# A change to a kernel

A Trainium2 kernel in raw Bass. Each change is traced through the code before it is run; then its result is given, and at the end why.

## The inputs

From the reference program:

~~~python
D_MODEL = 1024
BATCH = 1
SEQ = 256
DEPTH = 1
CHUNK = 64
HEAD_DIM = 64
N_HEADS_SB = 4
N_HEADS_CH = 8
CONV_CH = 256
CONV_WIDTH = 3
N_PREV_CHUNKS = 8
BAND = (N_PREV_CHUNKS + 1) * CHUNK
REL_CLIP = 128
Q_BLOCK = 128
D_SB = N_HEADS_SB * HEAD_DIM
D_CH = N_HEADS_CH * HEAD_DIM
D_MIX = D_SB + D_CH + CONV_CH
D_IN = 3 * D_SB + 3 * D_CH + 3 * CONV_CH
N_OUT_GROUPS = D_MIX // HEAD_DIM
D_FF = ((8 * D_MODEL // 3 + 255) // 256) * 256
EPS = 1e-6
GMLP_WIDTH = 768
GMLP_GROUPS = 4
GMLP_GROUP_DIM = GMLP_WIDTH // GMLP_GROUPS
GMLP_CHUNK = 128
HEADS_PER_GROUP = 4
DILATED_GROUPS = ((128, 1), (512, 4), (2048, 16))
N_ATTN_GROUPS = 3
N_ATTN_HEADS = N_ATTN_GROUPS * HEADS_PER_GROUP
ATTN_WIDTH = N_ATTN_HEADS * HEAD_DIM
ATTN_OUT_WIDTH = HEADS_PER_GROUP * HEAD_DIM
ATTN_BLOCK = 128
ROPE_THETA = 500000.0
ROT_DIM = HEAD_DIM // 4
N_BRANCHES = 2
IN_WIDTH = 2 * GMLP_WIDTH + 3 * ATTN_WIDTH + N_BRANCHES * D_MODEL
D_FF_2 = 2816
_drawn_inputs = setup_inputs
def setup_inputs(seed=0):
    out = dict(first_inputs(seed))
    for name, value in second_inputs(seed + 1).items():
        if name != "x":
            out[name + "_2"] = value
    return out
def setup_inputs(seed=0):
    import zlib
    import numpy as np
    out = dict(_drawn_inputs(seed))
    spreads = {}
    factors = {'q_norm_w': 4.219,
     'k_norm_w': 5.337,
     'out_norm_w': 3.388,
     'ffn_norm_w': 4.665,
     'mix_norm_g_2': 7.198,
     'gmlp_norm_g_2': 27.676,
     'ffn_norm_g_2': 16.537,
     'conv_b_2': 47.222,
     'final_norm_g_2': 8.111,
     'b_spatial_2': 3.419}
    for name, (base, spread) in spreads.items():
        noise = np.random.default_rng([zlib.crc32(name.encode()), seed]).standard_normal(out[name].shape)
        drawn = base * np.exp(spread * noise) if base else spread * noise
        out[name] = __import__('jax').numpy.asarray(drawn.astype(out[name].dtype))
    for name, factor in factors.items():
        out[name] = (out[name] * factor).astype(out[name].dtype)
    return out
~~~

## The kernel

This version passes the check below. Parts that the changes do not touch are left out, as marked.

~~~python
import concourse.bass as bass
from concourse import mybir
import numpy as np
F32 = mybir.dt.float32
F32R = mybir.dt.float32r
I32 = mybir.dt.int32
ALU = mybir.AluOpType
ACT = mybir.ActivationFunctionType
AX = mybir.AxisListType
D = 1024
FF = 2816
NF = FF // 128
# ... lines 13 to 35 left out
TURNS = {8: -1.6105975943630455, 16: 2.3772461169130457, 24: -0.8939688666801969}
def split_angle(v):
    hi = round(TURNS[v] * 1024) / 1024
# ... lines 39 to 104 left out
    def done(self, *name):
        self.count += 1
        self.also(*name)
        return self.sem, 1
    def also(self, *name):
        assert not name or self.value.setdefault(name, self.count) == self.count, name
    def of(self, *name):
        return self.sem, self.value[name] if self.counted else 0
    def now(self):
        return self.sem, self.count
# ... lines 115 to 117 left out
    def wait_ge(self, sem, value):
        if self.had.get(sem.name, 0) < value:
            self.had[sem.name] = value
            self.engine.wait_ge(sem, value)
class Count:
    def then_inc(self, sem, value):
        return self
    def wait_ge(self, sem, value):
        return self
# ... lines 127 to 131 left out
def flat(ap):
    return ap.rearrange("p a b -> p (a b)")
# ... lines 134 to 167 left out
def two_block_program(nc, T, out):
    def at(off, name, shape, dt=F32):
        return nc.alloc_sbuf_tensor_at(name, shape, dt, offset=off)
    class Arena:
        def __init__(self, lo, hi=229360):
            self.lo, self.hi = lo, hi
        def __call__(self, name, shape, dt=F32):
# ... lines 175 to 180 left out
            assert self.lo <= self.hi, (name, self.lo, self.hi)
            return at(off, name, shape, dt)
# ... lines 183 to 193 left out
    xsq = at((M.lo + 511) // 512 * 512, "xsq", [128, KT, 256])
# ... lines 195 to 201 left out
    first = at(xb_at, "first", [128, KT, XT + 512])
    last = at(xa_at, "last", [128, D])
    junk = at(xa_at + 4096, "junk", [128, D])
# ... lines 205 to 210 left out
    N = Arena(phase)
    qa_at = N.lo
    qa = N("qa", [128, 2, 512])
    va = N("va", [128, 2, 256])
    qb_at = N.lo
    qb = N("qb", [128, 2, 512])
    kb_at = N.lo
    kb = N("kb", [128, 2, 512])
    vb = N("vb", [128, 2, 512])
# ... lines 220 to 225 stand in the diff
    sbmask = N("sbmask", [128, 3, 128])
    tri_r = N("tri_r", [128, 128], F32R)
    negs_r = N("negs_r", [128, 128], F32R)
    dgr = N("dgr", [128, 2, 128])
    rbc_at = N.lo
    rbc = N("rbc", [128, 256])
    r2bc = N("r2bc", [128, 256])
# ... lines 233 to 242 stand in the diff
    sb_hl, cv_hl = [[at(o + 2048 * j, f"sq{p}{o}", [128, 512], F32R) for j, p in enumerate("hl")]
                    for o in (qa_at, qta_at)]
    cvf = at(rbc_at, "cvf", [128, 512])
    st = N("st", [128, 4, 16])
    hst = N("hst", [128, 2, 2, 16])
    qkg = N("qkg", [128, 1])
    nmx = N("nmx", [128, 16])
    den = N("den", [128, 16])
    rden = N("rden", [128, 16])
    cva = at(qb_at, "cva", [128, 2, 256])
    cvh = at(qb_at + 2048, "cvh", [128, 2, 256])
    cvy = at(kb_at, "cvy", [128, 2, 256])
# ... lines 255 to 272 left out
    both = [at(xa_at + 2048 * i, f"both{i}", [128, 2, 256]) for i in range(2)]
    turned = [at(xa_at + 4096 + 2048 * i, f"turned{i}", [128, 2, 256]) for i in range(2)]
    kept = at(xa_at + 8192, "kept", [128, 2, 256])
    circle = at(xa_at + 10240, "circle", [128, 2, 256])
    spare = at(xa_at, "spare", [128, 2, 768])
    N = Arena(C.lo)
    qt = N("qt", [128, 6, 256])
    kt = N("kt", [128, 6, 256])
    angles = at((N.lo + 511) // 512 * 512, "angles", [128, 2, 2, 128])
# ... lines 282 to 289 left out
    N.lo = max(N.lo, K.lo)
# ... lines 291 to 299 left out
    pb = [nc.alloc_psum_tensor(f"bank{i}", [128, 512], F32) for i in range(8)]
# ... lines 301 to 306 left out
    s_vec, s_x, s_bias, s_ws, s_bb, s_pos = [semaphore(n) for n in ("vec", "x", "bias", "ws", "bb", "pos")]
# ... lines 308 to 315 left out
    def sync(e):
# ... lines 317 to 333 left out
        e.dma_start(bias[:, :, :], T["bias"]).then_inc(s_bias, 16)
# ... lines 335 to 351 left out
        for hf in range(2):
# ... lines 353 to 362 left out
    def tensor(e):
        w = Waits(e)
        def mm(o, l, r, start, stop):
            return e.matmul(o, l, r, start=start, stop=stop)
# ... lines 367 to 372 left out
        def token_unit(u, width, k0, ts, xh, xl, banks, parity=False):
            h, l = whi[u % NH], wlo[u % NH]
            for t in ts:
                rows = slice(t, 256, 2) if parity else slice(t * 128, t * 128 + 128)
# ... lines 377 to 388 left out
        def feature_pair(u, banks, x, second_free):
# ... lines 390 to 395 left out
            mm(pb[banks[1]][:, :], h2[:, 0:128], flat(x[:, 0, :, :]), True, False)
            for k in range(KT):
                m = mm(pb[banks[0]][:, 0:256], l[:, k * 128:k * 128 + 128], x[:, k, 0, :], False, k == KT - 1)
            m.then_inc(*pe.done("free", u))
            for k in range(KT):
                mm(pb[banks[1]][:, 0:256], l2[:, k * 128:k * 128 + 128], x[:, k, 0, :], False, False)
            for k in range(1, KT):
                m = mm(pb[banks[1]][:, :], h2[:, k * 128:k * 128 + 128], flat(x[:, k, :, :]), False, k == KT - 1)
# ... lines 404 to 408 left out
        for _ in range(WARM):
            mm(pb[6][:, 0:128], ones[:, :], ones[:, :], True, True)
        for k in range(KT):
            u, i = k // 2, k % 2
            h, l = whi[u][:, half_cols(i)], wlo[u][:, half_cols(i)]
            w.wait_ge(*act.of("hi", u, i))
            for t in range(2):
                mm(pb[t][:, :], xa_h[:, k, t * 128:t * 128 + 128], h, k == 0, False)
            w.wait_ge(*dve.of("xlo", k))
            for t in range(2):
                mm(pb[t][:, :], xa_l[:, k, t * 128:t * 128 + 128], h, False, False)
            w.wait_ge(*dve.of("lo", u, i))
            for t in range(2):
                m = mm(pb[t][:, :], xa_h[:, k, t * 128:t * 128 + 128], l, False, k == KT - 1)
            if i == 1:
                m.then_inc(*pe.done("free", u))
        def group_1(i, n):
            width = GROUPS_1[i][1]
            banks = (2 * (i % 2), 2 * (i % 2) + 1)
            u = GROUP_1[i] + n
            w.wait_ge(*dve.of("lo", u))
            for t in range(2):
                if i >= 2 and n == 0:
                    w.wait_ge(*act.of("group", i - 2, t))
                m = token_unit(u, width, n * (UNIT // width), (t,), xa_h, xa_l, banks)
            m.then_inc(*pe.done("free", u))
# ... lines 435 to 437 left out
            for half_, bank in ((0, 4), (1, 5)):
                for b in range(2):
                    for t in range(2):
                        c, i = b * 256 + t * 128, half_ * 256 + b * 128
                        m = tr(pb[bank][:, c:c + 128], qa[:, t, i:i + 128])
                m.then_inc(*pe.done("sbT", half_))
        def sb_scores(b):
# ... lines 445 to 459 stand in the diff
                mm(o[:, 0:384], tri_r[:, :], hi[:, :], True, False)
                mm(o[:, 128:256], negs_r[:, :], hi[:, 256:384], False, False)
                w.wait_ge(*dve.of("Ll", h))
# ... lines 463 to 483 stand in the diff
                w.wait_ge(*freed(hf))
                for b in range(2):
                    for t in range(2):
                        c, i = b * 256 + t * 128, (2 * hf + b) * 128
                        m = tr(pb[bank][:, c:c + 128], src[:, t, i:i + 128])
                m.then_inc(*pe.done("chT", n, hf))
        group_1(1, 0)
        w.wait_ge(*dve.of("square sum"))
        for t in range(2):
            m = mm(pb[7][:, t:t + 1], xsq[:, 0, t * 128:t * 128 + 128], ones[:, 0:1], True, True)
        m.then_inc(*pe.done("mean"))
        group_1(1, 1)
        group_1(2, 0)
# ... lines 497 to 522 stand in the diff
        ch_transposes(kb, 1, lambda hf: act.of("ch qT", hf))
        def conv_unit(n):
            u, bank = CONV + n, n % 2
            w.wait_ge(*dve.of("lo", u))
            w.wait_ge(*(act.of("group", 4, bank) if n < 2 else dve.of("conv", n - 2)))
            feature_unit(u, bank, xa).then_inc(*pe.done("free", u))
        def ch_score(h):
# ... lines 530 to 534 left out
            else:
                w.wait_ge(*dve.of("ch score", h - 2, 0))
            mm(pb[bank][:, 0:256], q[:, 128:256], k, True, True)
            mm(pb[bank][:, 256:384], q[:, 0:128], k[:, 0:128], True, True).then_inc(*pe.done("ch score", h))
        def ch_probs(h):
            bank, s = 6 + h % 2, wk[h % 4]
            w.wait_ge(*act.of("ch exp", h, 0))
            if h == 0:
                w.wait_ge(*act.of("sb ln"))
            elif h == 1:
                w.wait_ge(*dve.of("sb scaled", 1))
            else:
                w.wait_ge(*act.of("ch pT", h - 2))
            for i, c in enumerate((256, 0, 128)):
                m = tr(pb[bank][:, i * 128:i * 128 + 128], s[:, c:c + 128])
            m.then_inc(*pe.done("ch T", h))
        def ch_out(n):
# ... lines 552 to 556 left out
            for k in range(2):
                for i in range(2):
# ... lines 559 to 561 left out
                    m = mm(o, vb[:, k, h * 64:h * 64 + 64], wk[4 + h % 4][:, 256 * k:256 + 128 * k], k == 0, k == 1)
# ... lines 563 to 637 left out
        for k in range(KT - HOLD):
# ... lines 639 to 642 left out
            for t in range(2):
                for hf in range(2):
                    if k == 0:
                        w.wait_ge(*(act.of("ch pT", 6 + hf) if t else dve.of("ch score", 6 + hf, 0)))
# ... lines 647 to 651 left out
            elif k == 1:
# ... lines 653 to 655 left out
                mm(pb[0][:, :], blk_r[:, :], cv_hl[1][:, :], False, True).then_inc(*pe.done("cv sums"))
# ... lines 657 to 752 left out
        def dl_scores(m):
# ... lines 754 to 757 left out
            for g in range(3):
# ... lines 759 to 762 left out
                for i in range(2):
                    r = slice(64 * i, 64 * i + 64)
                    if g == 0 and m > 0:
                        w.wait_ge(*dve.of("dl score", m - 1, i))
                    x = mm(pb[4 + 2 * i][:, c], qt[r, 2 * g + p, t * 128:t * 128 + 128], kt[r, 2 * g + p, keys], True, True)
                    if g == 2:
                        x.then_inc(*pe.done("dl score", m, i))
# ... lines 770 to 788 left out
        def token_mix_split(c):
            bank = 4 + c // 2
            w.wait_ge(*dve.of("dl score", 3, c // 4))
# ... lines 792 to 796 left out
        def token_mix(i, cs):
            bank = 4 + i
            w.wait_ge(*(act.of("dl pT", 3, 0) if i == 1 else dve.of("dl score", 3, i // 2)))
# ... lines 800 to 896 left out
        for n, (bank, c0, c1) in enumerate(((6, 0, 512), (7, 512, 768), (0, 768, 1024))):
# ... lines 898 to 905 left out
    def scalar(e):
        w = Waits(e)
        ready = {"unit": 4}
        def op(o, i, f, **options):
            return e.activation(o, i, f, **options)
        def copy(o, i, **options):
            return e.activation(o, i, ACT.Copy, **options)
        def hi_to(n):
            for u in range(ready["unit"], min(n, NU - 1) + 1):
                w.wait_ge(*landed(u))
                if u >= NH:
                    w.wait_ge(*pe.of("free", u - NH))
                copy(whi[u % NH][:, :], raw_of(u)).then_inc(*act.done("hi", u))
                ready["unit"] = u + 1
        e.preload_act_table_set("natural_log_exp_and_others")
        for k in range(KT):
            u, i = k // 2, k % 2
            w.wait_ge(s_first[k], 16)
            copy(xa_h[:, k, :], first[:, k, 0:256], scale=first[:, k, 256:257]).then_inc(*act.done("xhi", k))
            copy(whi[u][:, half_cols(i)], first[:, k, XT:XT + 512]).then_inc(*act.done("hi", u, i))
# ... lines 926 to 928 left out
        hi_to(6)
        def group_1(i, dst):
            width = GROUPS_1[i][1]
            if i:
                w.wait_ge(*pool.of("rstd", 0))
            w.wait_ge(*pe.of("free", GROUP_1[i] + width // 128 - 1))
            for t in range(2):
# ... lines 936 to 958 stand in the diff
                if n == 1:
                    w.wait_ge(*dve.of("head sum", 0, t))
                op(sq[t][:, :], x[:, t, :], ACT.Square, scale=0.125).then_inc(*act.done("head square", n, t))
        group_1(0, qa)
        hi_to(10)
        group_1(1, va)
        hi_to(11)
        w.wait_ge(*dve.of("dgr"))
        copy(dgr_h[:, :], flat(dgr[:, :, :])).then_inc(*act.done("dgrh"))
        w.wait_ge(*pe.of("sbT", 0))
        copy(flat(qta[:, :, :]), pb[4][:, :], scale=0.125).then_inc(*act.done("sb qT"))
# ... lines 970 to 995 stand in the diff
            copy(flat(qtb[:, 2 * hf:2 * hf + 2, :]), pb[4 + hf][:, :], scale=qkg[:, 0:1]).then_inc(*act.done("ch qT", hf))
        w.wait_ge(*dve.of("head sum", 1, 0))
        w.wait_ge(*pe.of("sb out", 1))
        op(sq[0][:, :], pb[7][:, :], ACT.Square, scale=0.125).then_inc(*act.done())
        w.wait_ge(*act.now())
        copy(sb_hl[0][:, :], sq[0][:, :]).then_inc(*act.done("sb hi"))
        hi_to(22)
        group_1(4, vb)
        hi_to(23)
        w.wait_ge(*pool.of("eps"))
        w.wait_ge(*pe.of("sb sums"))
        op(sq[0][:, :], pb[6][:, :], ACT.Ln, bias=eps[:, 0:1]).then_inc(*act.done("sb ln"))
        w.wait_ge(*act.now())
        op(sq[0][:, :], sq[0][:, :], ACT.Exp, scale=-0.5).then_inc(*act.done("sb root"))
        def conv(n, o):
# ... lines 1011 to 1013 left out
            copy(o, pb[n % 2][:, 256:512]).then_inc(*act.done("conv", n))
        def ch_exp(h):
            s = wk[h % 4]
            for c, t in ((slice(0, 256), 1), (slice(256, 384), 0)):
                i = h // 4 * 8 + t * 4 + h % 4
                w.wait_ge(*dve.of("ch score", h, t))
                op(s[:, c], s[:, c], ACT.Exp, bias=nmx[:, i:i + 1], scale=-1.0,
                   accum_out=den[:, i:i + 1]).then_inc(*act.done("ch exp", h, t))
        def ch_probs(h):
            w.wait_ge(*pe.of("ch T", h))
            copy(wk[4 + h % 4][:, :], pb[6 + h % 2][:, 0:384]).then_inc(*act.done("ch pT", h))
        def ch_back(n):
            c = slice(n % 2 * 256, n % 2 * 256 + 256)
            w.wait_ge(*pe.of("ch out", n))
            copy(sq[n // 2][:, c], pb[2 + n % 2][:, c]).then_inc(*act.done("ch oT", n))
        def ch_square(g):
            w.wait_ge(*dve.of("ch y", g))
            op(sq[g][:, :], yt[g][:, :], ACT.Square, scale=0.125).then_inc(*act.done("ch square", g))
        def ch_finish(g):
            w.wait_ge(*pe.of("ch yT", g))
            for b in range(2):
                k = 2 + 2 * g + b
                copy(xb_h[:, k, :], pb[2 + g][:, b * 256:b * 256 + 256],
                     scale=vec[:, V_ON + k:V_ON + k + 1]).then_inc(*act.done("y", k))
# ... lines 1038 to 1041 left out
        w.wait_ge(*dve.of("sb scaled", 1))
        copy(xb_h[:, 0:2, :], yt[0][:, :].rearrange("p (k t) -> p k t", k=2)).then_inc(*act.done("y", 0))
# ... lines 1044 to 1073 left out
        op(cvf[:, :], flat(cvy[:, :, :]), ACT.Square, scale=0.125).then_inc(*act.done())
        w.wait_ge(*act.now())
        copy(cv_hl[0][:, :], cvf[:, :]).then_inc(*act.done("cv hi"))
# ... lines 1077 to 1080 left out
        op(cvf[:, :], pb[0][:, :], ACT.Ln, bias=eps[:, 0:1]).then_inc(*act.done("cv ln"))
        w.wait_ge(*act.now())
        op(cvf[:, :], cvf[:, :], ACT.Exp, scale=-0.5).then_inc(*act.done("cv root"))
        w.wait_ge(*dve.of("cv scaled", 1))
        copy(xb_h[:, 6:8, :], cvy[:, :, :]).then_inc(*act.done("y", 6))
# ... lines 1086 to 1102 left out
        def norm(s, u0, dst):
# ... lines 1104 to 1110 left out
            copy(xn[:, 0:512], xn[:, 0:512], scale=rstd[:, 1:2]).then_inc(*act.done("xn", s))
# ... lines 1112 to 1114 left out
        def ffn(n, base):
            g = gated[n]
            def high(f):
# ... lines 1118 to 1120 left out
                copy(g.hh[f % 6][:, :], g.hx[f % 2][:, :]).then_inc(*act.done("hh", n, f))
# ... lines 1122 to 1126 left out
            def gated_1(f):
# ... lines 1128 to 1130 left out
                else:
                    op(g.ga[f % 2][:, :], g.gr[f % 2][:, :], ACT.Identity, scale=vec[:, V_C2 + 3 * f + 2:V_C2 + 3 * f + 3],
                       bias=vec[:, V_CB + f:V_CB + f + 1]).then_inc(*act.done("tap", n, f))
# ... lines 1134 to 1139 left out
            copy(g.ux[0][:, :], pb[0][:, :]).then_inc(*act.done("ux", n, 0))
            hi_to(base + 8)
            w.wait_ge(*pe.of("free", base + 3))
            copy(g.ux[1][:, :], pb[1][:, :]).then_inc(*act.done("ux", n, 1))
            for what, f, u in ffn_plan(base):
# ... lines 1145 to 1165 left out
                if f == 0:
                    for i in range(2):
                        w.wait_ge(*pe.of("upT", n, i))
                        copy(flat(g.uf[:, 2 * i:2 * i + 2, :]), pb[i][:, :]).then_inc(*act.done("uf", n, i))
                w.wait_ge(*pe.of("free", u))
                copy(g.gr[f % 2][:, :], pb[bank][:, 256:512]).then_inc(*act.done("gate", n, f))
                if what == "gu":
# ... lines 1173 to 1177 left out
                    copy(g.hx[f % 2][:, :], pb[bank + 1][:, 256:512]).then_inc(*act.done("up", n, f))
# ... lines 1179 to 1187 left out
        def dl_exp(m):
            for i in range(2):
                s, n = sc[i][:, :], 2 * m + i
                w.wait_ge(*dve.of("dl score", m, i))
                op(s, s, ACT.Exp, bias=dmin[:, n:n + 1], scale=-1.0,
                   accum_out=dden[:, n:n + 1]).then_inc(*act.done("dl exp", m, i))
        def dl_probs(m):
# ... lines 1195 to 1197 left out
            copy(pt[0][:, :], pb[5][:, :]).then_inc(*act.done("dl pT", m, 0))
        def u_high(c):
            w.wait_ge(*pe.of("free", U_2 + c))
            copy(uT[:, c, :], pb[c % 3][:, 256:512]).then_inc(*act.done("u", c))
        def qk_high(j, h):
# ... lines 1203 to 1206 left out
            copy(both[j % 2][:, h, :], pb[qk_banks(j)[h]][:, 256:512], **scaled).then_inc(*act.done("qk", j, h))
# ... lines 1208 to 1211 left out
        def token_high(i):
            w.wait_ge(*dve.of("token", i))
            copy(xa_h[:, 2 * i:2 * i + 2, :], yy[i][:, :].rearrange("p (k t) -> p k t", k=2)).then_inc(*act.done("token", i))
        hi_to(105)
        w.wait_ge(*pe.of("circle"))
        copy(flat(circle[:, :, :]), pb[4][:, :]).then_inc(*act.done("circle"))
        hi_to(106)
        w.wait_ge(*pe.of("free", GROUP_2[0] + 3))
        for t in range(2):
            copy(vtok[:, t, 0:256], pb[t][:, 0:256]).then_inc(*act.done())
# ... lines 1222 to 1259 left out
        copy(xa_h[:, 6:8, :].rearrange("p k (i a) -> p k i a", a=2),
             pb[3][:, :].rearrange("p (k a i) -> p k i a", k=2, a=2)).then_inc(*act.done("dl hi"))
# ... lines 1262 to 1270 left out
        for what, d, u in merge_plan():
            if what == "gate":
                for b in range(2):
# ... lines 1274 to 1281 left out
                    copy(sg[d % 4][:, 256 * b:256 * b + 256], pb[b][:, 256:512]).then_inc(*act.done("gate sum", d, b))
                    if (d, b) == (0, 0):
                        token_high(1)
            elif what == "br":
# ... lines 1286 to 1289 left out
                for b in range(2):
                    if d:
                        w.wait_ge(*dve.of("m", d - 1))
                    copy(mt[:, 256 * b:256 * b + 256], pb[2 + b][:, 256:512]).then_inc(*act.done("branch", d, b))
# ... lines 1294 to 1296 left out
                copy(mh[d % 6][:, :], mx[d % 2][:, :]).then_inc(*act.done("mh", d))
# ... lines 1298 to 1302 left out
        for hf in range(2):
            c = half_cols(hf)
            w.wait_ge(*dve.of("res", 4, 0, hf))
            op(junk[:, c], xres[:, 0, c], ACT.Square, scale=1.0 / 32, accum_out=ss[:, hf:hf + 1]).then_inc(*act.done("sq", 4, 0, hf))
        w.wait_ge(*dve.of("end weighted", 0, 1))
        w.wait_ge(*pool.of("rstd", 4, 0))
        for hf in range(2):
            c = half_cols(hf)
            copy(xn[:, c], xn[:, c], scale=rstd[:, 0:1]).then_inc(*act.done("end", 0, hf))
        for n, c in ((0, slice(0, 512)), (1, slice(512, 768))):
            w.wait_ge(*dve.of("res", 4, 1, n))
            op(junk[:, c], xres[:, 1, c], ACT.Square, scale=1.0 / 32, accum_out=ss[:, 2 + n:3 + n]).then_inc(*act.done("sq", 4, 1, n))
        w.wait_ge(*dve.of("end weighted", 1, 2))
        w.wait_ge(*pool.of("rstd", 4, 1))
        copy(last[:, LAST:D], last[:, LAST:D], scale=rstd[:, 1:2]).then_inc(*act.done("end", 1, 1))
# ... lines 1318 to 1320 left out
    def vector(e):
        w = Waits(e)
        ready = {"unit": 4}
        def tt(o, a, b, op):
            return e.tensor_tensor(out=o, in0=a, in1=b, op=op)
# ... lines 1326 to 1329 left out
        def stt(o, a, s, b, op0, op1):
            return e.scalar_tensor_tensor(out=o, in0=a, scalar=s, in1=b, op0=op0, op1=op1)
        def low(o, src, hi):
            return tt(o, src, hi.bitcast(F32), ALU.subtract)
        def low_gain(o, src, gain, hi):
            return stt(o, src, gain, hi.bitcast(F32), ALU.mult, ALU.subtract)
        def lo_to(n):
            for u in range(ready["unit"], min(n, NU - 1) + 1):
                w.wait_ge(*act.of("hi", u))
                low(wlo[u % NH][:, :], raw_of(u), whi[u % NH][:, :]).then_inc(*dve.done("lo", u))
                ready["unit"] = u + 1
        def join(o, bank, copied):
            w.wait_ge(*copied)
            return tt(o, pb[bank][:, 0:256], o, ALU.add)
        e.memset(ones[:, :], 1.0).then_inc(*dve.done("ones"))
        for k in range(KT):
# ... lines 1346 to 1348 left out
            w.wait_ge(*act.of("hi", u, i))
            c = half_cols(i)
            low(wlo[u][:, c], first[:, k, XT:XT + 512], whi[u][:, c]).then_inc(*dve.done("lo", u, i))
        lo_to(4)
        for i in range(2):
            k = 4 * i
            w.wait_ge(*act.of("square", i))
            tt(xsq[:, k:k + 2, :], xsq[:, k:k + 2, :], xsq[:, k + 2:k + 4, :], ALU.add).then_inc(*dve.done())
            w.wait_ge(*dve.now())
            tt(xsq[:, k, :], xsq[:, k, :], xsq[:, k + 1, :], ALU.add).then_inc(*dve.done())
        w.wait_ge(*dve.now())
        tt(xsq[:, 0, :], xsq[:, 0, :], xsq[:, 4, :], ALU.add).then_inc(*dve.done("square sum"))
        lo_to(6)
        w.wait_ge(*pe.of("mean"))
# ... lines 1363 to 1388 stand in the diff
                e.tensor_reduce(hst[:, n, 0, 8 * t:8 * t + 8], by64(sq[t][:, :]), AX.X,
                                ALU.add).then_inc(*dve.done("head sum", n, t))
        def head_scale(n, x):
            w.wait_ge(*pool.of("head root", n))
            for t in range(2):
                tt(by64(x[:, t, :]), by64(x[:, t, :]), over64(hst[:, n, 1, 8 * t:8 * t + 8]),
                   ALU.mult).then_inc(*dve.done("head norm", n, t))
# ... lines 1396 to 1401 left out
            w.wait_ge(*pool.of("ident"))
            ts(dgr[:, t, :], ident[:, :], rstd[:, t:t + 1], -1.0, ALU.mult, ALU.mult).then_inc(
                *(dve.done("dgr") if t else dve.done()))
        lo_to(11)
        w.wait_ge(*act.of("dgrh"))
        low(dgr_l[:, :], flat(dgr[:, :, :]), dgr_h[:, :]).then_inc(*dve.done("dgrl"))
        w.wait_ge(*pe.of("sbT", 1))
# ... lines 1409 to 1428 stand in the diff
        w.wait_ge(*act.of("sb hi"))
        low(sb_hl[1][:, :], sq[0][:, :], sb_hl[0][:, :]).then_inc(*dve.done("sb lo"))
        lo_to(21)
        head_scale(1, kb)
        lo_to(22)
        for hf in range(2):
            w.wait_ge(*pe.of("chT", 1, hf))
            e.tensor_copy(flat(ktb[:, 2 * hf:2 * hf + 2, :]), pb[4 + hf][:, :]).then_inc(*dve.done("ch kT", hf))
        lo_to(23)
        w.wait_ge(*act.of("sb root"))
        for b in range(2):
            c = slice(b * 256, b * 256 + 256)
            stt(yt[0][:, c], pb[7][:, c], vec[:, V_ON + b:V_ON + b + 1], sq[0][:, c], ALU.mult,
                ALU.mult).then_inc(*dve.done("sb scaled", b))
        def conv(n, o):
            join(o, n % 2, act.of("conv", n)).then_inc(*dve.done("conv", n))
        def ch_score(h):
            bank, s = 4 + h % 2, wk[h % 4]
            w.wait_ge(*pool.of("bias"))
            w.wait_ge(*pe.of("ch score", h))
            if h >= 4:
                w.wait_ge(*pe.of("ch T", h - 4))
            for c0, c1, m0, t in ((0, 256, 0, 1), (256, 384, 128, 0)):
                i = (h // 4) * 8 + t * 4 + h % 4
                e.tensor_tensor_reduce(s[:, c0:c1], pb[bank][:, c0:c1], bias[:, h, m0:256], -1.0, BIG, ALU.add, ALU.min,
                                       nmx[:, i:i + 1]).then_inc(*dve.done("ch score", h, t))
        def conv_taps(ft):
# ... lines 1456 to 1458 left out
            tt(h, h, cva[:, ft, :], ALU.mult).then_inc(*dve.done())
            w.wait_ge(*act.of("r2bc"))
            w.wait_ge(*dve.now())
            tt(h, h, r2bc[:, :], ALU.mult).then_inc(*dve.done())
# ... lines 1463 to 1465 left out
            stt(cvy[:, ft, 1:256], cvh[:, ft, 0:255], taps[1], cvy[:, ft, 1:256], ALU.mult, ALU.add).then_inc(*dve.done())
            w.wait_ge(*dve.now())
            stt(cvy[:, ft, 2:256], cvh[:, ft, 0:254], taps[0], cvy[:, ft, 2:256], ALU.mult, ALU.add).then_inc(*dve.done())
            w.wait_ge(*dve.now())
            tt(y, y, rbc[:, :], ALU.mult).then_inc(*dve.done("conv y", ft))
        def conv_gate(ft):
            w.wait_ge(*dve.of("conv", 4 + ft))
            tt(cvy[:, ft, :], cvh[:, ft, :], cvy[:, ft, :], ALU.mult).then_inc(*dve.done("cv out", ft))
        def ch_divide(g):
# ... lines 1475 to 1478 left out
            tt(by64(yt[g][:, :]), by64(pb[3][:, :]), over64(rden[:, 8 * g:8 * g + 8]),
               ALU.mult).then_inc(*dve.done("ch y", g))
        def ch_sums(g):
            w.wait_ge(*act.of("ch square", g))
            e.tensor_reduce(st[:, g, 0:8], by64(sq[g][:, :]), AX.X, ALU.add).then_inc(*dve.done("ch sum", g))
        def ch_scale(g):
            w.wait_ge(*pool.of("ch root", g))
            w.wait_ge(*dve.of("ch y", g))
            tt(by64(yt[g][:, :]), by64(yt[g][:, :]), over64(st[:, g, 8:16]), ALU.mult).then_inc(*dve.done("ch scaled", g))
# ... lines 1488 to 1498 left out
        low(xb_l[:, 0:2, :], yt[0][:, :].rearrange("p (k t) -> p k t", k=2), xb_h[:, 0:2, :]).then_inc(*dve.done("y", 0))
# ... lines 1500 to 1523 left out
        w.wait_ge(*act.of("cv hi"))
        low(cv_hl[1][:, :], cvf[:, :], cv_hl[0][:, :]).then_inc(*dve.done("cv lo"))
# ... lines 1526 to 1535 left out
        low(xb_l[:, 6:8, :], cvy[:, :, :], xb_h[:, 6:8, :]).then_inc(*dve.done("y", 6))
# ... lines 1537 to 1539 left out
        def residual(s, t):
            for hf in range(2):
                c = half_cols(hf)
                w.wait_ge(*pe.of("acc", s, t, hf))
                tt(xres[:, t, c], pb[4 + 2 * t + hf][:, :], xres[:, t, c], ALU.add).then_inc(*dve.done("res", s, t, hf))
        def weigh(s, t, hf, gain):
            c = half_cols(hf)
            stt(xn[:, c], xres[:, t, c], rstd[:, t:t + 1], gain[:, c], ALU.mult, ALU.mult).then_inc(*dve.done("norm", s, t, hf))
# ... lines 1548 to 1553 left out
        def norm(s, u0, slot, landed_rows, dst):
# ... lines 1555 to 1569 left out
            tt(xn[:, 0:512], xres[:, 1, 0:512], gain[:, 0:512], ALU.mult).then_inc(*dve.done("weighted", s))
# ... lines 1571 to 1575 left out
        def ffn(n, base):
            g = gated[n]
            def tap(f):
                if n == 2:
# ... lines 1580 to 1582 left out
                    stt(ga[:, 1:256], gr[:, 0:255], taps[1], ga[:, 1:256], ALU.mult, ALU.add).then_inc(*dve.done())
                    w.wait_ge(*dve.now())
                    stt(ga[:, 2:256], gr[:, 0:254], taps[0], ga[:, 2:256], ALU.mult, ALU.add).then_inc(*dve.done("taps", f))
            def product(f):
                w.wait_ge(*act.of("uf", n, 1))
                w.wait_ge(*act.of("g", n, f))
                tt(g.hx[f % 2][:, :], g.uf[:, f, :], g.ga[f % 2][:, :], ALU.mult).then_inc(*dve.done("x", n, f))
                low_product(f)
            def low_product(f):
                w.wait_ge(*act.of("hh", n, f))
                low(g.hl[f % 6][:, :], g.hx[f % 2][:, :], g.hh[f % 6][:, :]).then_inc(*dve.done("hl", n, f))
            lo_to(base + 8)
            for what, f, u in ffn_plan(base):
# ... lines 1596 to 1614 left out
                if what == "gu":
# ... lines 1616 to 1621 left out
                    tt(x, x, ga, ALU.mult).then_inc(*dve.done("x", n, f))
# ... lines 1623 to 1625 left out
        def dl_scores(m):
            p, t = DL[m]
            for i in range(2):
# ... lines 1629 to 1632 left out
                w.wait_ge(*pe.of("dl score", m, i))
                e.tensor_tensor_reduce(s, pb[4 + 2 * i][:, :], flat(dmask[:, t, :, :]), 1.0, BIG, ALU.add, ALU.min,
                                       dmin[:, n:n + 1]).then_inc(*dve.done("dl score", m, i))
# ... lines 1636 to 1656 left out
        def qk_turn(j):
# ... lines 1658 to 1661 left out
            e.stream_shuffle(x, flat(both[j % 2][:, :, :]), SWAP).then_inc(*dve.done())
# ... lines 1663 to 1675 left out
        def token_product(i):
            w.wait_ge(*act.of("gelu", i))
            w.wait_ge(*dve.of("mixed", i))
            tt(yy[i][:, :], yy[i][:, :], flat(uT[:, 2 * i:2 * i + 2, :]), ALU.mult).then_inc(*dve.done("token", i))
# ... lines 1680 to 1713 left out
        w.wait_ge(*act.of("dl hi"))
        o, ol = [x[:, 6:8, :].rearrange("p k (i a) -> p k i a", a=2) for x in (xa_h, xa_l)]
        low(ol, pb[3][:, :].rearrange("p (k a i) -> p k i a", k=2, a=2), o).then_inc(*dve.done("dl lo"))
# ... lines 1717 to 1724 left out
        for what, d, u in merge_plan():
# ... lines 1726 to 1734 left out
            elif what == "br":
# ... lines 1736 to 1741 left out
                tt(mt[:, :], mt[:, :], sg[d % 4][:, :], ALU.mult).then_inc(*dve.done())
                w.wait_ge(*dve.now())
                tt(x, mt[:, 0:256], mt[:, 256:512], ALU.add).then_inc(*dve.done("m", d))
                w.wait_ge(*act.of("mh", d))
                low(ml[d % 6][:, :], x, mh[d % 6][:, :]).then_inc(*dve.done("m lo", d))
# ... lines 1747 to 1754 left out
        for hf in range(2):
            c = half_cols(hf)
            w.wait_ge(*dve.of("res", 4, 0, hf))
            tt(xn[:, c], xres[:, 0, c], gain[:, c], ALU.mult).then_inc(*dve.done("end weighted", 0, hf))
        for n, (bank, c0, c1) in enumerate(((6, 0, 512), (7, 512, 768), (0, 768, 1024))):
            c, added = slice(c0, c1), slice(c0, D) if n == 1 else slice(c0, c1)
            w.wait_ge(*pe.of("end", n))
            tt(xres[:, 1, added], pb[bank][:, 0:added.stop - c0], xres[:, 1, added], ALU.add).then_inc(*dve.done("res", 4, 1, n))
# ... lines 1763 to 1767 left out
            tt(last[:, c], xres[:, 1, c], gain[:, c], ALU.mult).then_inc(*dve.done("end weighted", 1, n))
# ... lines 1769 to 1771 left out
    def gpsimd(e):
# ... lines 1773 to 1775 left out
        def tt(o, a, b, op):
            return e.tensor_tensor(out=o, in0=a, in1=b, op=op)
# ... lines 1778 to 1794 left out
        e.tensor_copy(negs_r[:, :], negs[:, :]).then_inc(*pool.done("negs"))
# ... lines 1796 to 1802 left out
        e.memset(sbmask[:, :, :], 0.0).then_inc(*pool.done())
        w.wait_ge(*pool.now())
        select(sbmask[:, 0, :], [[1, 128]], ALU.is_gt, -BIG, 0, -1).then_inc(*pool.done())
        select(sbmask[:, 2, :], [[1, 128]], ALU.is_gt, -BIG, 0, -1).then_inc(*pool.done("sbmask"))
# ... lines 1807 to 1888 left out
        for b, v in parts:
            hi, lo = split_angle(v)
# ... lines 1891 to 2023 left out
~~~

## The check

Each version is built for the chip and then run in the instruction-level simulator with its race detector on. The run must end, and the outputs must be finite and agree with the reference within bounds. A version can fail by a data race, a semaphore race, a deadlock, NaN or inf, wrong values, a read of memory that it has not written, or a refusal by the build. The simulator fills memory that was never written with NaN and refuses most reads of bytes that still belong to an earlier tile.

## Change 1, to the kernel above

~~~diff
--- before.py
+++ after.py
@@ -220,6 +220,7 @@
     qta_at = N.lo
     qta = N("qta", [128, 2, 256])
     kta = N("kta", [128, 2, 256])
+    qtb_at = N.lo
     qtb = N("qtb", [128, 4, 256])
     ktb = N("ktb", [128, 4, 256])
     bias = N("bias", [128, 8, 256])
@@ -233,10 +234,18 @@
     wk_at = (N.lo + 511) // 512 * 512
     tri, negs = [at(wk_at + 512 * i, n, [128, 128]) for i, n in enumerate(("tri", "negs"))]
     wk = [N(f"wk{i}", [128, 384]) for i in range(8)]
-    L_h, L_l = [[at(wk_at + (4 * i + j) * 1536, f"L{j}{i}", [128, 384], F32R) for i in range(2)] for j in range(2)]
     blk = at(wk_at + 1024, "blk", [128, 128])
     dgr_h, dgr_l = [at(N.lo + 1024 * i, f"dgr{p}", [128, 256], F32R) for i, p in enumerate("hl")]
+    yt_at = N.lo
     yt = [N(f"yt{i}", [128, 512]) for i in range(2)]
+    masked_at = [wk_at, wk_at + 4 * 1536, qtb_at, qtb_at + 1536]
+    plus_at = [wk_at + 1536, wk_at + 5 * 1536, qtb_at + 4608, qtb_at + 6144]
+    L_at = [wk_at + 2 * 1536, wk_at + 6 * 1536, qtb_at + 3072, yt_at]
+    zm, sp, L = [[at(o, f"{n}{h}", [128, 384]) for h, o in enumerate(places)]
+                 for n, places in (("zm", masked_at), ("sp", plus_at), ("L", L_at))]
+    gm = [wk[3], wk[7], sp[2], sp[3]]
+    L_h, L_l = [[at(o, f"L{n}{h}", [128, 384], F32R) for h, o in enumerate(places)]
+                for n, places in (("h", masked_at), ("l", L_at))]
     sq = [N(f"sq{i}", [128, 512]) for i in range(2)]
     blk_r = N("blk_r", [128, 128], F32R)
     eps = N("eps", [128, 1])
@@ -445,15 +454,14 @@
             w.wait_ge(*act.of("sb qT"))
             w.wait_ge(*dve.of("sb kT"))
             for i in range(2):
-                q, k, bank = qta[64 * i:64 * i + 64, b, :], kta[64 * i:64 * i + 64, b, :], 4 + i
-                if b == 1:
-                    w.wait_ge(*dve.of("after", i))
+                q, k, bank = qta[64 * i:64 * i + 64, b, :], kta[64 * i:64 * i + 64, b, :], 4 + 2 * b + i
                 mm(pb[bank][:, 0:256], k[:, 0:128], q, True, True)
                 m = mm(pb[bank][:, 256:384], k[:, 128:256], q[:, 128:256], True, True)
                 m.then_inc(*pe.done("sb score", 2 * b + i))
         def sb_after(b):
             for i in range(2):
-                h, hi, lo, o = 2 * b + i, L_h[i], L_l[i], pb[4 + i]
+                h = 2 * b + i
+                hi, lo, o = L_h[h], L_l[h], pb[4 + h]
                 w.wait_ge(*act.of("Lh", h))
                 w.wait_ge(*pool.of("negs"))
                 w.wait_ge(*dve.of("zm", h))
@@ -463,21 +471,20 @@
                 mm(o[:, 0:384], tri_r[:, :], lo[:, :], False, False)
                 mm(o[:, 128:256], negs_r[:, :], lo[:, 256:384], False, True).then_inc(*pe.done("after", h))
         def sb_out(b):
-            if b == 0:
-                w.wait_ge(*act.of("rbc"))
+            w.wait_ge(*dve.of("after", 3))
             for k in range(2):
                 for i in range(2):
-                    h, gm = 2 * b + i, wk[4 * i + 3]
+                    h = 2 * b + i
                     w.wait_ge(*act.of("weight", h))
                     o = pb[7][64 * i:64 * i + 64, 256 * b + 128 * k:256 * b + 256]
-                    m = mm(o, va[:, k, h * 64:h * 64 + 64], gm[:, 256 * k:256 + 128 * k], k == 0, k == 1)
+                    m = mm(o, va[:, k, h * 64:h * 64 + 64], gm[h][:, 256 * k:256 + 128 * k], k == 0, k == 1)
             m.then_inc(*pe.done("sb out", b))
         def spread_rows():
             w.wait_ge(*act.of("dgrh"))
             w.wait_ge(*dve.of("dgrl"))
             w.wait_ge(*pool.of("negs"))
-            mm(pb[7][:, 0:256], negs_r[:, :], dgr_h[:, :], True, False)
-            mm(pb[7][:, 0:256], negs_r[:, :], dgr_l[:, :], False, True).then_inc(*pe.done("rows"))
+            mm(pb[6][:, 0:256], negs_r[:, :], dgr_h[:, :], True, False)
+            mm(pb[6][:, 0:256], negs_r[:, :], dgr_l[:, :], False, True).then_inc(*pe.done("rows"))
         def ch_transposes(src, n, freed):
             for hf in range(2):
                 bank = 4 + hf
@@ -497,26 +504,25 @@
         sb_transposes()
         group_1(2, 1)
         sb_scores(0)
+        sb_scores(1)
         group_1(2, 2)
         group_1(2, 3)
-        group_1(3, 0)
+        for n in range(4):
+            group_1(3, n)
+        sb_after(0)
+        sb_after(1)
+        group_1(4, 0)
+        group_1(4, 1)
+        sb_out(0)
+        sb_out(1)
         spread_rows()
-        sb_after(0)
-        group_1(3, 1)
-        sb_out(0)
-        sb_scores(1)
-        group_1(3, 2)
-        group_1(3, 3)
-        group_1(4, 0)
-        sb_after(1)
-        group_1(4, 1)
         w.wait_ge(*dve.of("head norm", 0, 1))
-        ch_transposes(qb, 0, lambda hf: dve.of("after", 2 + hf))
-        sb_out(1)
+        ch_transposes(qb, 0, lambda hf: dve.of("after", hf))
         group_1(4, 2)
         group_1(4, 3)
         w.wait_ge(*dve.of("sb lo"))
         w.wait_ge(*pool.of("blk"))
+        w.wait_ge(*act.of("rbc"))
         mm(pb[6][:, :], blk_r[:, :], sb_hl[0][:, :], True, False)
         mm(pb[6][:, :], blk_r[:, :], sb_hl[1][:, :], False, True).then_inc(*pe.done("sb sums"))
         w.wait_ge(*dve.of("head norm", 1, 1))
@@ -936,23 +942,21 @@
                 scaled = {"scale": rstd[:, t:t + 1]} if i else {}
                 copy(dst[:, t, 0:width], pb[2 * (i % 2) + t][:, 0:width], **scaled).then_inc(*act.done("group", i, t))
         def softplus(b):
-            for i in range(2):
-                zm, sp = wk[4 * i:4 * i + 2]
-                w.wait_ge(*dve.of("zm", 2 * b + i))
-                op(sp[:, :], zm[:, :], ACT.Abs).then_inc(*act.done())
+            for h in (2 * b, 2 * b + 1):
+                w.wait_ge(*dve.of("zm", h))
+                op(sp[h][:, :], zm[h][:, :], ACT.Abs).then_inc(*act.done())
                 w.wait_ge(*act.now())
-                op(sp[:, :], sp[:, :], ACT.Exp, scale=-1.0).then_inc(*act.done())
+                op(sp[h][:, :], sp[h][:, :], ACT.Exp, scale=-1.0).then_inc(*act.done())
                 w.wait_ge(*act.now())
-                op(sp[:, :], sp[:, :], ACT.Ln, bias=1.0).then_inc(*act.done("sp", 2 * b + i))
+                op(sp[h][:, :], sp[h][:, :], ACT.Ln, bias=1.0).then_inc(*act.done("sp", h))
         def rest_high(b):
-            for i in range(2):
-                w.wait_ge(*dve.of("g", 2 * b + i))
-                copy(L_h[i][:, :], wk[4 * i + 2][:, :]).then_inc(*act.done("Lh", 2 * b + i))
+            for h in (2 * b, 2 * b + 1):
+                w.wait_ge(*dve.of("g", h))
+                copy(L_h[h][:, :], L[h][:, :]).then_inc(*act.done("Lh", h))
         def weights(b):
-            for i in range(2):
-                gm = wk[4 * i + 3]
-                w.wait_ge(*dve.of("after", 2 * b + i))
-                op(gm[:, :], gm[:, :], ACT.Exp).then_inc(*act.done("weight", 2 * b + i))
+            for h in (2 * b, 2 * b + 1):
+                w.wait_ge(*dve.of("after", h))
+                op(gm[h][:, :], gm[h][:, :], ACT.Exp).then_inc(*act.done("weight", h))
         def head_squares(n, x):
             for t in range(2):
                 w.wait_ge(*act.of("group", 2 + n, t))
@@ -970,26 +974,22 @@
         hi_to(12)
         softplus(0)
         hi_to(13)
+        softplus(1)
         rest_high(0)
-        hi_to(14)
         group_1(2, qb)
         head_squares(0, qb)
-        hi_to(15)
+        hi_to(14)
+        rest_high(1)
+        hi_to(17)
+        group_1(3, kb)
+        head_squares(1, kb)
+        weights(0)
+        weights(1)
+        hi_to(20)
         w.wait_ge(*pe.of("rows"))
-        copy(rbc[:, :], pb[7][:, 0:256]).then_inc(*act.done("rbc"))
+        copy(rbc[:, :], pb[6][:, 0:256]).then_inc(*act.done("rbc"))
         w.wait_ge(*act.now())
         op(r2bc[:, :], rbc[:, :], ACT.Square).then_inc(*act.done("r2bc"))
-        weights(0)
-        hi_to(16)
-        softplus(1)
-        hi_to(17)
-        rest_high(1)
-        hi_to(18)
-        group_1(3, kb)
-        head_squares(1, kb)
-        hi_to(19)
-        weights(1)
-        hi_to(20)
         for hf in range(2):
             w.wait_ge(*pool.of("qkg"))
             w.wait_ge(*pe.of("chT", 0, hf))
@@ -1363,26 +1363,26 @@
         ts(mean[:, 0:2], pb[7][:, 0:2], 1.0 / D, EPS, ALU.mult, ALU.add).then_inc(*dve.done("mean"))
         lo_to(9)
         def masked(b):
-            for i in range(2):
+            for h in (2 * b, 2 * b + 1):
                 w.wait_ge(*pool.of("sbmask"))
-                w.wait_ge(*pe.of("sb score", 2 * b + i))
-                tt(wk[4 * i][:, :], pb[4 + i][:, 0:384], flat(sbmask[:, :, :]), ALU.add).then_inc(*dve.done("zm", 2 * b + i))
+                w.wait_ge(*pe.of("sb score", h))
+                tt(zm[h][:, :], pb[4 + h][:, 0:384], flat(sbmask[:, :, :]), ALU.add).then_inc(*dve.done("zm", h))
         def logs(b):
-            for i in range(2):
-                zm, sp, L, gm = wk[4 * i:4 * i + 4]
-                w.wait_ge(*act.of("sp", 2 * b + i))
-                stt(L[:, :], zm[:, :], 0.0, sp[:, :], ALU.max, ALU.add).then_inc(*dve.done("L", 2 * b + i))
-                stt(gm[:, :], zm[:, :], 0.0, sp[:, :], ALU.min, ALU.subtract).then_inc(*dve.done("g", 2 * b + i))
+            for h in (2 * b, 2 * b + 1):
+                w.wait_ge(*act.of("sp", h))
+                stt(L[h][:, :], zm[h][:, :], 0.0, sp[h][:, :], ALU.max, ALU.add).then_inc(*dve.done("L", h))
+                if b == 1:
+                    w.wait_ge(*dve.now())
+                stt(gm[h][:, :], zm[h][:, :], 0.0, sp[h][:, :], ALU.min, ALU.subtract).then_inc(*dve.done("g", h))
         def rest_low(b):
-            for i in range(2):
-                w.wait_ge(*act.of("Lh", 2 * b + i))
-                low(L_l[i][:, :], wk[4 * i + 2][:, :], L_h[i][:, :]).then_inc(*dve.done("Ll", 2 * b + i))
+            for h in (2 * b, 2 * b + 1):
+                w.wait_ge(*act.of("Lh", h))
+                low(L_l[h][:, :], L[h][:, :], L_h[h][:, :]).then_inc(*dve.done("Ll", h))
         def after(b):
-            for i in range(2):
-                gm = wk[4 * i + 3]
-                w.wait_ge(*dve.of("g", 2 * b + i))
-                w.wait_ge(*pe.of("after", 2 * b + i))
-                tt(gm[:, :], pb[4 + i][:, 0:384], gm[:, :], ALU.add).then_inc(*dve.done("after", 2 * b + i))
+            for h in (2 * b, 2 * b + 1):
+                w.wait_ge(*dve.of("g", h))
+                w.wait_ge(*pe.of("after", h))
+                tt(gm[h][:, :], pb[4 + h][:, 0:384], gm[h][:, :], ALU.add).then_inc(*dve.done("after", h))
         def head_sums(n):
             for t in range(2):
                 w.wait_ge(*act.of("head square", n, t))
@@ -1409,20 +1409,18 @@
         e.tensor_copy(flat(kta[:, :, :]), pb[5][:, :]).then_inc(*dve.done("sb kT"))
         lo_to(12)
         masked(0)
+        masked(1)
         logs(0)
         lo_to(13)
+        logs(1)
         rest_low(0)
+        head_sums(0)
         lo_to(14)
-        head_sums(0)
-        lo_to(15)
+        rest_low(1)
+        lo_to(16)
+        head_scale(0, qb)
+        lo_to(17)
         after(0)
-        lo_to(16)
-        masked(1)
-        logs(1)
-        lo_to(17)
-        rest_low(1)
-        head_scale(0, qb)
-        lo_to(19)
         after(1)
         head_sums(1)
         lo_to(20)
~~~

### Trace

1. The hunks, in diff order.
- Allocation: `qtb_at` and `yt_at` are recorded. Lists `zm, sp, L` of four `[128, 384]` buffers (1536 bytes per partition) replace the per-`i` use of `wk`. `gm` is `wk[3], wk[7], sp[2], sp[3]`. `L_h` lies on `masked_at` and `L_l` on `L_at`.
- PE helpers: `sb_scores(b)` uses bank `4 + 2 * b + i` and drops its `after` wait. `sb_after` indexes by h. `sb_out` waits for `dve.of("after", 3)` in place of `rbc`. `spread_rows` goes from bank 7 to bank 6.
- PE order: both score calls come early, both `sb_after` calls follow group 3, then two units of group 4, both `sb_out` calls and `spread_rows`. A `rbc` wait stands before the sums.
- ACT: the helpers index by h, and the `rbc` copy moves behind `weights(1)`.
- DVE: the helpers index by h, `logs` gains a wait for b == 1, and the order changes.

2. Do heads 2 and 3 fit in qtb and ktb? `qtb` and `ktb` are 4096 bytes each, 8192 together if adjacent. The pieces run zm2 0-1536, zm3 1536-3072, L2 3072-4608, sp2 4608-6144, sp3 6144-7680. They neither overlap nor reach 8192. The arena's rounding is left out, but 4096 is a multiple of 512.

3. Is a head-2 or head-3 buffer overwritten early by the real qtb or ktb? `qtb` is written by ACT after `pe.of("chT", 0, hf)`. Those transposes stand behind `sb_after(1)` and `sb_out(1)` on PE, and the Trainium skill's TensorE page has matmuls complete in program order. So the PE reads of `L_h[2]`, `L_h[3]` and `L_l[2]` are over. `ktb` is written after `pe.of("chT", 1, hf)`, later still, so `gm[2]` and `gm[3]` have been consumed. No clash here.

4. Aliases inside one head. `L_h[h]` replaces `zm[h]`: ACT copies only after `dve.of("g", h)`, which follows the last read of `zm[h]`. `L_l[h]` replaces `L[h]` in an elementwise operation with equal output and first input, and `act.of("Lh", h)` precedes it. For h = 2, 3 `gm[h]` is `sp[h]` itself. The `L` instruction reads `sp[h]` first, and `if b == 1: w.wait_ge(*dve.now())` stands between. For h = 0, 1 `gm` is separate. This placement is sound.

5. Banks. Scores of heads 2 and 3 go to banks 6 and 7. Bank 7 held the mean columns, read by the DVE `ts(mean...)`. PE waits for `sb kT`, a later DVE count, so that read is over. `sb_after` rewrites bank 4 + h only after `zm` h. `sb_out` writes bank 7 after `after` 3, the last read of bank 7. `spread_rows` overwrites bank 6, whose last reader is `after` 2, already counted below `after` 3. The sums in bank 6 wait for `act.of("rbc")`. `ch_transposes(qb, ...)` waits for `after` 0 and 1, the readers of banks 4 and 5.

6. Can the new order deadlock? PE reaches group 3's last unit, taken as unit 13. DVE does `lo_to(13)` after `logs(0)`, needing `softplus(0)`, needing only `masked(0)`. ACT `rest_high(1)` needs `logs(1)`, needing `softplus(1)`, which stands earlier on ACT. PE `sb_after(1)` then needs `Ll` 3, given before DVE reaches `after(0)`. `weights(1)` needs `after` 3, and PE has passed `sb_after(1)` without needing it. Group 4's first two units, 14 and 15, have `lo_to(16)` ahead of `after(0)` on DVE. `hi_to(20)` waits for `free` of 20 - NH. NH itself is left out; with 6 that is unit 14, issued before `sb_out`. No cycle appears in the printed waits.

7. The remaining place is `L_at[3] = yt_at`. What else stands at those bytes? The lines are `dgr_h, dgr_l = [[...]` in the form `at(N.lo + 1024 * i, f"dgr{p}", [128, 256], F32R)`, followed directly by `yt_at = N.lo`. No allocation comes between, so both start at the same offset. `dgr_h` covers yt_at+0 to 1024 and `dgr_l` 1024 to 2048. `L[3]` and `L_l[3]` cover 0 to 1536: all of `dgr_h` and the first 128 of `dgr_l`'s 256 columns.

8. Is `dgr` dead by then? ACT writes `dgr_h` and DVE writes `dgr_l` before the scores. Their PE reader is `spread_rows`: `mm(pb[6][:, 0:256], negs_r[:, :], dgr_h[:, :], True, False)` and the same with `dgr_l`. Formerly it stood before `sb_after(0)`, and heads lived only in `wk`. Now PE runs `sb_after(0)`, `sb_after(1)`, two units of group 4, both `sb_out` calls and then `spread_rows`.

9. Order of write and read. `sb_after(1)` for h = 3 contains `w.wait_ge(*dve.of("Ll", h))`, so DVE has finished `L[3]` and `L_l[3]` before PE passes it. `spread_rows` comes later on the same PE queue, so it reads the low remainder of head 3 on every schedule. Its waits `dgrh` and `dgrl` were met long ago and protect nothing afterwards.

10. Would this be a race instead? The write precedes the read by the `Ll` wait. The write of `L[3]` comes after `dgr` was written: DVE waited for `dgrh` before making `dgr_l`, and `sp` 3 depends on DVE's later `zm` 3 count. A later write of `yt[0]` waits for `sb root`, behind `sb sums`, behind `spread_rows`. All is ordered. The bytes are written and finite: masked scores give `L` = 0, and L_l is an F32R difference.

11. What does the wrong read do? `rbc` should hold the per-token reciprocal root on every partition. Instead each column is a sum of `L_l[3]` values through `negs_r`, plus half a leftover of `dgr_l`. `r2bc` is its square. `conv_taps` multiplies by `r2bc` before the shifted taps and by `rbc` after them. The later normalisation could cancel a positive per-token factor, but not a wrong sign, nor a wrong factor mixed across neighbouring tokens. So the convolution part (256 of 1024 mixed features) goes wrong. `Ln` there is of a sum of squares with bias `eps`, so no NaN source shows.

12. Weighing. The waits and banks hold. The one fault is certain on every schedule: `spread_rows` reads `dgr_h` and `dgr_l` after `L[3]` and `L_l[3]` have replaced them, fully ordered and finite. The run is expected to end with finite outputs that miss the reference.

Verdict before the run: it gives wrong values (chance of passing: 3 in 100).

### Result

The version read memory that it had not written, or went out of bounds.

~~~text
RuntimeError: Attempt to read data for sbuf tensor dgrh_114 (id: 71) accessed memory that's potentially conflicting with
  - Ll3_137 (line 170, 
~~~

## Trying a fix

Steps 7 to 9 found it: `dgrh_114` (id 71) is the `dgr_h` that `spread_rows` reads, and `Ll3_137` is `L_l[3]` on `yt_at`. Line 170, given for `Ll3_137`, is the shared `at` helper; the message is cut there. `yt[1]` offers a disjoint place.

~~~diff
--- before.py
+++ after.py
@@ -241,5 +241,5 @@
     masked_at = [wk_at, wk_at + 4 * 1536, qtb_at, qtb_at + 1536]
     plus_at = [wk_at + 1536, wk_at + 5 * 1536, qtb_at + 4608, qtb_at + 6144]
-    L_at = [wk_at + 2 * 1536, wk_at + 6 * 1536, qtb_at + 3072, yt_at]
+    L_at = [wk_at + 2 * 1536, wk_at + 6 * 1536, qtb_at + 3072, yt_at + 2048]
     zm, sp, L = [[at(o, f"{n}{h}", [128, 384]) for h, o in enumerate(places)]
                  for n, places in (("zm", masked_at), ("sp", plus_at), ("L", L_at))]
~~~

`dgr_h` and `dgr_l` end at `yt_at + 2048`, where `L[3]` and `L_l[3]` now begin. Their 1536 bytes fit in the 2048 of `yt[1]`, whose printed writer, `ch_divide(1)`, comes much later. No count or total space changes. The remaining risks are a left-out alias of `yt[1]`, or a second fault behind the aborted read; the waits and banks in steps 5 and 6 still hold, so passing is likely. Chance of passing: 88 in 100.

The patched version passed the check.

The pass confirms that the overlap was the fault and that no second one stops this check; the patched version was not run on a chip. The patch cures it and gives up no part of the change. The forecast guessed at left-out lines: the `yt` tiles' adjacency and the place of the `ch_divide(1)` call. `ch_scale` also writes `yt[g]`. Moving `dgr_h` and `dgr_l` to `N.lo + 2048` instead should also separate them.

## Why change 1 failed

The deciding rule is the check's own: most reads under the old name of bytes that another tensor has taken since are refused, even when the accesses are ordered. Before the change the four heads' buffers lay in `wk`, apart from the row factors.

A chip would be harmed too: by the code, the matmul would multiply head 3's remainder instead of the row factors, and `rbc` and `r2bc` would be wrong (not run).

The trace in hindsight. The error is in step 12 and the verdict, which expected the run to end with finite wrong outputs. What step 10 says of order and of written bytes holds, but it was taken to settle that the run would end. Step 10 asked only whether the bytes were written and ordered, and never whether they still belonged to the tensor being read. The check states that the simulator "refuses most reads of bytes that still belong to an earlier tile"; the message shows that ownership also counts when a later tensor has taken the bytes. The two buffers are separate names from separate `at(...)` calls, so the printed code and that rule gave reason to expect a refused read. Step 11's values describe what a chip would compute, not what this check meets first. The patched version passed, so the waits and banks of steps 5 and 6 held in this check.

To carry over. When a change overlays a new buffer on old bytes and also delays the old buffer's last reader, compare byte ranges against the new order. In this simulator, most ordered reads under the old name after the new tensor's write are refused as a memory fault before any value is compared.
